# A change to a kernel

A Trainium2 kernel in Tile. Each change is traced through the code before it is run; then its result is given, and at the end why.

## The inputs

From the reference program:

~~~python
D_MODEL = 1024
BATCH = 1
SEQ = 512
DEPTH = 1
A_HEADS = 8
A_GROUPS = 2
A_HPG = A_HEADS // A_GROUPS
HEAD_DIM = 64
A_WIDTH = A_HEADS * HEAD_DIM
KV_WIDTH = A_GROUPS * HEAD_DIM
CMP_BLOCK = 32
CMP_STRIDE = 16
CMP_HIDDEN = 128
SLC_BLOCK = 64
SLC_TOP_N = 16
WINDOW = 512
Q_BLOCK = 128
ROPE_THETA = 10000.0
FORCE_SCORE = 1e30
B_HEADS = 4
B_KDIM = 128
B_VDIM = 128
B_FWIDTH = B_HEADS * B_KDIM
B_WIDTH = B_HEADS * B_VDIM
CHUNK = 64
NORM_EPS = 1e-5
IN_SPLITS = (A_WIDTH,
             6 * KV_WIDTH,
             A_HEADS * 3,
             A_WIDTH,
             B_FWIDTH,
             B_FWIDTH,
             B_WIDTH,
             B_WIDTH,
             D_MODEL,
             D_MODEL)
IN_WIDTH = sum(IN_SPLITS)
SPLIT_POINTS = tuple(int(v) for v in np.cumsum(IN_SPLITS)[:-1])
kernel_name = "nsa_hgrn2_gated_parallel_deepnorm"
_drawn_inputs = setup_inputs
def setup_inputs(seed: int = 0) -> dict:
    key = jax.random.key(seed)
    ks = jax.random.split(key, 20)
    beta = (8 * DEPTH) ** -0.25
    nrm = lambda k, shape, s: jax.random.normal(k, shape, jnp.float32) * s
    return {
        "x": nrm(ks[0], (BATCH, SEQ, D_MODEL), 1.0),
        "w_in": nrm(ks[1], (DEPTH, D_MODEL, IN_WIDTH), D_MODEL ** -0.5),
        "b_in": nrm(ks[2], (DEPTH, IN_WIDTH), 0.01),
        "pe_cmp_k": nrm(ks[3], (DEPTH, CMP_BLOCK, HEAD_DIM), 0.1),
        "w_cmp_k1": nrm(ks[4], (DEPTH, CMP_BLOCK * HEAD_DIM, CMP_HIDDEN), (CMP_BLOCK * HEAD_DIM) ** -0.5),
        "w_cmp_k2": nrm(ks[5], (DEPTH, CMP_HIDDEN, HEAD_DIM), CMP_HIDDEN ** -0.5),
        "pe_cmp_v": nrm(ks[6], (DEPTH, CMP_BLOCK, HEAD_DIM), 0.1),
        "w_cmp_v1": nrm(ks[7], (DEPTH, CMP_BLOCK * HEAD_DIM, CMP_HIDDEN), (CMP_BLOCK * HEAD_DIM) ** -0.5),
        "w_cmp_v2": nrm(ks[8], (DEPTH, CMP_HIDDEN, HEAD_DIM), CMP_HIDDEN ** -0.5),
        "hgrn_lb_logits": nrm(ks[9], (DEPTH + 1, B_FWIDTH), 0.1),
        "hgrn_norm_g": 1.0 + nrm(ks[10], (DEPTH, B_WIDTH), 0.01),
        "w_branch_a": nrm(ks[11], (DEPTH, A_WIDTH, D_MODEL), beta * A_WIDTH ** -0.5),
        "w_branch_b": nrm(ks[12], (DEPTH, B_WIDTH, D_MODEL), beta * B_WIDTH ** -0.5),
        "w_out": nrm(ks[13], (DEPTH, D_MODEL, D_MODEL), beta * D_MODEL ** -0.5),
        "ln_g": 1.0 + nrm(ks[14], (DEPTH, D_MODEL), 0.01),
        "ln_b": nrm(ks[15], (DEPTH, D_MODEL), 0.01),
    }
def setup_inputs(seed=0):
    import zlib
    import numpy as np
    out = dict(_drawn_inputs(seed))
    spreads = {}
    factors = {'b_in': 8.0,
     'pe_cmp_k': 8.0,
     'w_cmp_k1': 8.0,
     'w_cmp_k2': 8.0,
     'pe_cmp_v': 8.0,
     'w_cmp_v1': 5.123,
     'w_cmp_v2': 4.009,
     'hgrn_lb_logits': 8.0,
     'hgrn_norm_g': 8.0,
     'w_branch_a': 2.974,
     'ln_g': 5.75,
     'ln_b': 5.727}
    for name, (base, spread) in spreads.items():
        noise = np.random.default_rng([zlib.crc32(name.encode()), seed]).standard_normal(out[name].shape)
        drawn = base * np.exp(spread * noise) if base else spread * noise
        out[name] = __import__('jax').numpy.asarray(drawn.astype(out[name].dtype))
    for name, factor in factors.items():
        out[name] = (out[name] * factor).astype(out[name].dtype)
    return out
~~~

## The kernel

This version passes the check below.

~~~python
from contextlib import ExitStack
import numpy as np
import concourse.bass as bass
import concourse.tile as tile
from concourse import mybir
from concourse._compat import with_exitstack
F32 = mybir.dt.float32
F32R = mybir.dt.float32r
I32 = mybir.dt.int32
AF = mybir.ActivationFunctionType
ALU = mybir.AluOpType
AX = mybir.AxisListType
S = 512
DM = 1024
P = 128
KT = DM // P
NEG = -1.0e30
ALPHA = 2.0 ** 0.25
EPS = 1e-5
C_Q, C_KV, C_G, C_ZA, C_QB, C_F, C_I, C_ZB, C_GA, C_GB = (
    0, 512, 1280, 1304, 1816, 2328, 2840, 3352, 3864, 4888)
C_END = 5912
_COLS = {"kcmp": C_KV, "vcmp": C_KV + 128, "kslc": C_KV + 256, "v0": C_KV + 384,
         "kwin": C_KV + 512, "v1": C_KV + 640}
for _n, _c, _k in (("qb", C_QB, 4), ("q", C_Q, 4), ("zb", C_ZB, 4), ("za", C_ZA, 4),
                   ("ga", C_GA, 8), ("gb", C_GB, 8)):
    _COLS.update({"%s%d" % (_n, _i): _c + 128 * _i for _i in range(_k)})
SEQ = "kcmp vcmp kslc kwin q0 q1 v zb0 q2 zb1 q3 zb2 zb3 za0 za1 za2 za3".split()
M_TILES = ("qb0 qb1 qb2 qb3 " + " ".join(SEQ).replace(" v ", " v0 v1 ") + " "
           "ga0 gb0 ga1 gb1 ga2 gb2 ga3 gb3 ga4 gb4 ga5 gb5 ga6 gb6 ga7 gb7").split()
M_INDEX = {n: i for i, n in enumerate(M_TILES)}
NB = 4 + len(M_TILES)
NV, PV = 256 + 24, 320
BRANCH = [("b", 0), ("b", 2), ("b", 4), ("a", 0), ("a", 2), ("b", 6), ("a", 4), ("a", 6)]
def _columns(name):
    c = np.arange(_COLS[name], _COLS[name] + 128)
    if name[0] == "q" and name[1] != "b" or name[:2] == "za":
        c = _COLS[name[:-1] + "0"] + 64 * int(name[-1]) + np.r_[0:64, 256:320]
    return c
O_LB = NB
O_NG = O_LB + 8
O_PEK = O_NG + 4
O_PEV = O_PEK + 16
O_END = O_PEV + 16
K_ID, K_TRI, K_CM, K_RV, K_SM, K_COS, K_SIN, K_MASK, K_END = (
    0, 128, 256, 384, 388, 900, 1412, 1924, 2436)
D = dict(h0=8, h2=4, h3=6, h4=2, h5=8, h6=5, n0=3, n1=2, n2=10, c0=1, c1=6, c2=7, c3=7,
         r0=5, p0=5, p1=13, a0=1, a1=3, a2=1, a3=1, a4=1, a5=1, s0=14, s1=21, s2=0, s3=3)
class _Weave:
    def __init__(self):
        self.now, self.runs = 0, []
    def start(self, chain, delay=0):
        self.runs.append([chain, self.now + delay])
    def tick(self):
        for run in list(self.runs):
            if run[1] <= self.now:
                wait = next(run[0], None)
                if wait is None:
                    self.runs.remove(run)
                else:
                    run[1] = self.now + wait
        self.now += 1
    def drain(self):
        while self.runs:
            self.tick()
@with_exitstack
def layer_kernel(ctx: ExitStack, tc: tile.TileContext, xT, xn, w0, wi, wf, wv, small, brow, consts,
                 w1, w2, wbr, wout, lng, lnb, out):
    nc = tc.nc
    V, A, G = nc.vector, nc.scalar, nc.gpsimd
    class T:
        @staticmethod
        def matmul(*a, **k):
            return tc.keep_in_program_order(nc.tensor.matmul(*a, **k))
        @staticmethod
        def transpose(*a, **k):
            return tc.keep_in_program_order(nc.tensor.transpose(*a, **k))
    def dma(o, i):
        tc.keep_in_program_order(nc.sync.dma_start(o, i))
    cst = ctx.enter_context(tc.tile_pool(name="cst", bufs=1))
    strm = ctx.enter_context(tc.tile_pool(name="strm", bufs=3))
    t2 = ctx.enter_context(tc.tile_pool(name="t2", bufs=67))
    sm = ctx.enter_context(tc.tile_pool(name="sm", bufs=8))
    pa = ctx.enter_context(tc.tile_pool(name="pa", bufs=2, space=bass.MemoryType.PSUM))
    pss = ctx.enter_context(tc.tile_pool(name="pss", bufs=2, space=bass.MemoryType.PSUM))
    pst = ctx.enter_context(tc.tile_pool(name="pst", bufs=2, space=bass.MemoryType.PSUM))
    pso = ctx.enter_context(tc.tile_pool(name="pso", bufs=2, space=bass.MemoryType.PSUM))
    def T2(n=512, dt=F32):
        return t2.tile([P, n], dt, name="t2", tag="t2")
    def SM(n, name):
        return sm.tile([P, n], F32, name="sm_" + name, tag="sm")
    def PA():
        return pa.tile([P, 512], F32, name="pa", tag="pa")
    def PS():
        return pss.tile([P, 512], F32, name="pss", tag="pss")
    def PT():
        return pst.tile([P, 512], F32, name="pst", tag="pst")
    def PO():
        return pso.tile([P, 512], F32, name="pso", tag="pso")
    def dma_act(o, i):
        tc.keep_in_program_order(A.dma_start(o, i))
    def act_set(name):
        return tc.keep_in_program_order(A.preload_act_table_set(name)).ins
    def split2(src, dst_hi, dst_lo):
        A.copy(dst_hi, src)
        V.tensor_tensor(dst_lo, src, dst_hi.bitcast(F32), ALU.subtract)
    first = T2(), T2()
    halves = slice(0, 256), slice(256, 512)
    for n in halves:
        dma(first[0][:, n], xT[:, 0, n])
        dma_act(first[1][:, n], w0[0][:, n])
    act_set("sigmoid_and_others")
    zero = T2(128)
    V.memset(zero, 0.0)
    warm = PO()
    for _ in range(7):
        T.matmul(warm[:, 0:128], zero, zero, start=True, stop=True)
    sml = cst.tile([P, O_END], F32, name="sml")
    con = cst.tile([P, K_SM], F32, name="con")
    xh, xl = [], []
    fps = [PO(), PO(), PS(), PS()]
    for kt in range(KT):
        xr, wr = first if kt == 0 else (T2(), T2())
        if kt:
            dma(xr, xT[:, kt])
            dma(wr, w0[kt])
        if kt == 4:
            dma(sml, small)
        h, l, wh, wl = T2(dt=F32R), T2(dt=F32R), T2(dt=F32R), T2(dt=F32R)
        xh.append(h)
        xl.append(l)
        if kt == 0:
            for n in halves:
                A.copy(h[:, n], xr[:, n])
                tc.keep_in_program_order(V.tensor_copy(wh[:, n], wr[:, n]))
                tc.keep_in_program_order(V.tensor_tensor(l[:, n], xr[:, n], h[:, n].bitcast(F32), ALU.subtract))
                tc.keep_in_program_order(V.tensor_tensor(wl[:, n], wr[:, n], wh[:, n].bitcast(F32), ALU.subtract))
            for i, j in ((0, 0), (1, 0), (0, 1), (1, 1)):
                for a, b in ((wh, h), (wh, l), (wl, h)):
                    for m in (2 * j, 2 * j + 1):
                        T.matmul(fps[m][:, halves[i]], a[:, 128 * m:128 * m + 128], b[:, halves[i]],
                                 start=i == 0 and a is wh and b is h, stop=False)
            continue
        A.copy(h, xr)
        V.tensor_copy(wh, wr)
        V.tensor_tensor(l, xr, h.bitcast(F32), ALU.subtract)
        V.tensor_tensor(wl, wr, wh.bitcast(F32), ALU.subtract)
        for a, b in ((wh, h), (wh, l), (wl, h)):
            for m in range(4):
                T.matmul(fps[m], a[:, 128 * m:128 * m + 128], b, start=False,
                         stop=kt == KT - 1 and a is wl)
    order = M_TILES + ["br%s%d" % b for b in BRANCH]
    raws, parts = {}, {}
    def load(i):
        if i < len(order) and i not in raws:
            raws[i] = strm.tile([P, 1024], F32, name="wraw", tag="wraw")
            dma(raws[i], wf[i] if i < len(M_TILES) else wbr[i - len(M_TILES)])
    def split(i):
        if i < len(order) and i not in parts:
            hi = strm.tile([P, 1024], F32R, name="whi", tag="whi")
            lo = strm.tile([P, 1024], F32R, name="wlo", tag="wlo")
            split2(raws[i], hi, lo)
            parts[i] = hi, lo
    for i in range(3):
        load(i)
    smask, cosT, sinT, amask = [T2() for _ in range(4)]
    dma(con, consts[:, 0:K_SM])
    for i, t in enumerate((smask, cosT, sinT, amask)):
        dma(t, consts[:, K_SM + 512 * i:K_SM + 512 * i + 512])
    ident = con[:, K_ID:K_ID + 128]
    tri = con[:, K_TRI:K_TRI + 128].bitcast(I32)
    cmask = con[:, K_CM:K_CM + 128].rearrange("p (i n) -> p i n", n=32)
    rvalid = con[:, K_RV:K_RV + 4]
    def bias(m):
        return sml[:, m:m + 1]
    ones = cst.tile([P, 32], F32, name="ones")
    G.memset(ones, 1.0 / 128.0)
    hbias = cst.tile([P, NB], F32, name="hbias")
    epst = cst.tile([P, 1], F32, name="epst")
    G.memset(epst, EPS)
    V.tensor_scalar(hbias, sml[:, 0:NB], 0.5, None, ALU.mult)
    attn_sb = [T2() for _ in range(4)]
    for t in attn_sb:
        G.memset(t, 0.0)
    kcB = cst.tile([P, 64], F32, name="kcB")
    vv = cst.tile([P, 4, 2, 256], F32R, name="vv")
    asum = cst.tile([P, 4, 512], F32, name="asum")
    vcB = cst.tile([P, 4, 128], F32, name="vcB")
    G.memset(kcB, 0.0)
    G.memset(vcB, 0.0)
    split(0)
    sig_f = []
    for m in range(4):
        s = T2()
        A.activation(s, fps[m], AF.Sigmoid, bias=bias(m))
        sig_f.append(s)
    split(1)
    weave = _Weave()
    def proj(name):
        i = M_INDEX[name]
        load(i + 3)
        split(i + 2)
        hi, lo = parts[i]
        ps = PA()
        for kt in range(KT):
            if kt % 2 == 0:
                weave.tick()
            c = slice(128 * kt, 128 * kt + 128)
            T.matmul(ps, hi[:, c], xh[kt], start=kt == 0, stop=False)
            T.matmul(ps, hi[:, c], xl[kt], start=False, stop=False)
            T.matmul(ps, lo[:, c], xh[kt], start=False, stop=kt == KT - 1)
        return ps, 4 + i
    def proj_i(tt):
        c = slice(128 * tt, 128 * tt + 128)
        ps = PA()
        for kt in range(KT):
            if kt % 2 == 0:
                weave.tick()
            T.matmul(ps, xh[kt][:, c], wis[kt][0], start=kt == 0, stop=False)
            T.matmul(ps, xh[kt][:, c], wis[kt][1], start=False, stop=False)
            T.matmul(ps, xl[kt][:, c], wis[kt][0], start=False, stop=kt == KT - 1)
        v = T2()
        tc.keep_in_program_order(V.tensor_tensor(v, ps, bri, ALU.add))
        vi.append(v)
    vtail = []
    def split_vtail():
        for k in range(2):
            raw, hi, lo = T2(NV), T2(NV, F32R), T2(NV, F32R)
            dma(raw, wv[k])
            split2(raw, hi, lo)
            vtail.append((hi, lo))
    def proj_v():
        i = M_INDEX["v0"]
        load(i + 3)
        split(i + 2)
        load(i + 4)
        for tt in range(4):
            c = slice(128 * tt, 128 * tt + 128)
            ps = PA()
            for kt in range(KT):
                if kt % 4 == 0:
                    weave.tick()
                if kt < 6:
                    n = slice(PV * (kt % 3), PV * (kt % 3) + NV)
                    hi, lo = (t[:, n] for t in parts[i + kt // 3])
                else:
                    hi, lo = vtail[kt - 6]
                T.matmul(ps[:, 0:NV], xh[kt][:, c], hi, start=kt == 0, stop=False)
                T.matmul(ps[:, 0:NV], xh[kt][:, c], lo, start=False, stop=False)
                T.matmul(ps[:, 0:NV], xl[kt][:, c], hi, start=False, stop=kt == KT - 1)
            v = T2(NV)
            tc.keep_in_program_order(V.tensor_tensor(v, ps[:, 0:NV], brv, ALU.add))
            vd = vv[:, tt].rearrange("p b (g c) -> p b g c", c=64)
            v4 = v[:, 0:256].rearrange("p (b g c) -> p b g c", b=2, c=64)
            split2(v4, vd[:, :, 0:4:3], vd[:, :, 1:3])
            G.tensor_copy(gat[:, tt], v[:, 256:NV])
            vts.append(vv[:, tt])
        gates()
        split(i + 3)
    def silu_tile(name):
        ps, m = proj(name)
        s, dst = T2(), T2()
        A.activation(s, ps, AF.Sigmoid, bias=bias(m))
        V.scalar_tensor_tensor(dst, ps, bias(m), s, ALU.add, ALU.mult)
        return dst
    def evac(name):
        ps, m = proj(name)
        r = T2()
        A.activation(r, ps, AF.Identity, bias=bias(m))
        return r
    def chunks(ap):
        return ap.rearrange("p (t c s) -> p t c s", c=2, s=64)
    def transpose4(src, n=4):
        ps = PT()
        for j in range(n):
            T.transpose(ps[:, 128 * j:128 * j + 128], src[:, 128 * j:128 * j + 128], ident)
        return ps
    lbt = cst.tile([P, 8], F32, name="lbt")
    lb, oml = lbt[:, 0:4], lbt[:, 4:8]
    def lower_bounds():
        l0, l1 = sml[:, O_LB:O_LB + 4], sml[:, O_LB + 4:O_LB + 8]
        lmx, lex = SM(4, "lmx"), SM(8, "lex")
        V.tensor_tensor(lmx, l0, l1, ALU.max)
        V.tensor_tensor(lex[:, 0:4], l0, lmx, ALU.subtract)
        V.tensor_tensor(lex[:, 4:8], l1, lmx, ALU.subtract)
        A.activation(lex, lex, AF.Exp)
        V.tensor_tensor(lmx, lex[:, 0:4], lex[:, 4:8], ALU.add)
        V.reciprocal(lmx, lmx)
        V.tensor_tensor(lb, lex[:, 0:4], lmx, ALU.mult)
        V.tensor_scalar(oml, lb, -1.0, 1.0, ALU.mult, ALU.add)
    ob = [None] * 4
    klf, osq, exps, zs = {}, {}, [], {}
    ngh = cst.tile([P, 4], F32, name="ngh")
    V.tensor_scalar(ngh, sml[:, O_NG:O_NG + 4], 0.5, None, ALU.mult)
    def hgrn(h):
        k, lf = klf[h]
        b = T2()
        V.tensor_tensor_scan(b, smask, lf, 0.0, ALU.mult, ALU.add)
        bc, kc, qc = chunks(b), chunks(k), chunks(qs[h])
        bl = bc[:, :, :, 63]
        cm = SM(16, "cm").rearrange("p (w t c) -> p w t c", w=2, c=2)
        V.memset(cm[:, 0, :, 1], 0.0)
        V.tensor_copy(cm[:, 0, :, 0], bl[:, :, 0])
        V.tensor_tensor(cm[:, 1, :, 0], bl[:, :, 0], bl[:, :, 1], ALU.add)
        V.tensor_copy(cm[:, 1, :, 1], bl[:, :, 1])
        eb, e1, e2 = T2(), T2(), T2()
        for w, e in ((1, e2), (0, e1)):
            V.tensor_tensor(chunks(e), cm[:, w].unsqueeze(3).to_broadcast([P, 4, 2, 64]), bc, ALU.subtract)
        yield D["h2"]
        A.activation(e2, e2, AF.Exp)
        A.activation(e1, e1, AF.Exp)
        A.activation(eb, b, AF.Exp)
        ke = T2(256)
        kev = ke.rearrange("p (t s) -> p t s", s=64)
        A.activation(kev, bc[:, :, 0], AF.Exp, scale=-1.0)
        dlab = SM(4, "dlab")
        A.activation(dlab, cm[:, 1, :, 0], AF.Exp)
        V.tensor_tensor(e2, e2, k, ALU.mult)
        yield D["h3"]
        V.tensor_tensor(e1, e1, k, ALU.mult)
        qeM, qeo = T2(), T2(256)
        ebc, qmc = chunks(eb), chunks(qeM)
        qov = qeo.rearrange("p (t s) -> p t s", s=64)
        V.tensor_tensor(qov, qc[:, :, 1], ebc[:, :, 1], ALU.mult)
        V.tensor_tensor(kev, kev, kc[:, :, 0], ALU.mult)
        V.tensor_tensor(qmc[:, :, 0], qc[:, :, 0], ebc[:, :, 0], ALU.mult)
        V.tensor_tensor(qmc[:, :, 1], qov, ebc[:, :, 0, 63:64].to_broadcast([P, 4, 64]), ALU.mult)
        yield D["h4"]
        kMT = T2()
        ps = transpose4(e2, 3)
        A.copy(kMT[:, 0:384], ps[:, 0:384])
        pst_ = PS()
        for t in range(4):
            T.matmul(pst_[0:64, 128 * t:128 * t + 64], ke[:, 64 * t:64 * t + 64],
                     qeM[:, 128 * t:128 * t + 64], start=True, stop=True)
        for t in range(4):
            T.matmul(pst_[:, 128 * t + 64:128 * t + 128], e1[:, 128 * t:128 * t + 128],
                     qeo[:, 64 * t:64 * t + 64], start=True, stop=True)
        at = attn_sb[h]
        V.copy_predicated(at[0:64].rearrange("p (t s) -> p t s", s=128),
                          tri[0:64].unsqueeze(1).to_broadcast([64, 4, 128]),
                          pst_[0:64].rearrange("p (t s) -> p t s", s=128))
        V.copy_predicated(chunks(at[64:128])[:, :, 1],
                          tri[64:128, 64:128].unsqueeze(1).to_broadcast([64, 4, 64]),
                          chunks(pst_[64:128])[:, :, 1])
        yield D["h5"]
        while len(vi) < 4:
            yield 1
        vt = [vi[t][:, 128 * h:128 * h + 128] for t in range(4)]
        pu = PS()
        for t in range(3):
            c = slice(128 * t, 128 * t + 128)
            T.matmul(pu[:, c], kMT[:, c], vt[t], start=True, stop=True)
        st = T2()
        V.tensor_copy(st[:, 0:128], pu[:, 0:128])
        for t in (1, 2):
            c = slice(128 * t, 128 * t + 128)
            V.scalar_tensor_tensor(st[:, c], st[:, 128 * t - 128:128 * t], dlab[:, t:t + 1], pu[:, c],
                                   ALU.mult, ALU.add)
        yield D["h6"]
        po = PO()
        for t in range(4):
            c = slice(128 * t, 128 * t + 128)
            T.matmul(po[:, c], vt[t], at[:, c], start=t == 0, stop=False)
        for t in range(1, 4):
            c = slice(128 * t, 128 * t + 128)
            T.matmul(po[:, c], st[:, 128 * t - 128:128 * t], qeM[:, c], start=False, stop=t == 3)
        o, sq = T2(), T2()
        A.activation(sq, po, AF.Square)
        A.copy(o, po)
        osq[h] = o, sq
    def hgrn_norm():
        while len(osq) < 4:
            yield 1
        yield D["n0"]
        pm = PS()
        for h in range(4):
            T.matmul(pm[32 * h:32 * h + 32], ones, osq[h][1], start=True, stop=True)
        rs = T2()
        V.tensor_scalar(rs, pm, EPS, None, ALU.add)
        yield D["n1"]
        nat = act_set("natural_log_exp_and_others")
        with tc.issue_after(nat):
            A.activation(rs, rs, AF.Ln)
            A.activation(rs, rs, AF.Exp, scale=-0.5)
        exps.append(act_set("exp_and_others"))
        rms = []
        for h in range(4):
            rms.append(T2())
            for b in range(4):
                dma(rms[h][32 * b:32 * b + 32], rs[32 * h:32 * h + 32])
            yield 3
        yield D["n2"] - 9
        for h in range(4):
            while "zb%d" % h not in zs:
                yield 1
            o = osq[h][0]
            G.tensor_tensor(o, o, rms[h], ALU.mult)
            yield 2
            V.scalar_tensor_tensor(o, o, ngh[:, h:h + 1], zs["zb%d" % h], ALU.mult, ALU.mult)
            ob[h] = T2(dt=F32R), T2(dt=F32R)
            split2(o, *ob[h])
            yield 1
    def cmp_hidden(a, de):
        tt = T2()
        for g in range(2):
            for r in range(2):
                dma(tt[64 * r:64 * r + 64, 256 * g:256 * g + 256],
                            de[64 * g:64 * g + 64, 256 * r:256 * r + 256])
        mv = [T2(), T2()]
        mvv = [t.rearrange("p (j g n) -> p j g n", j=8, g=2) for t in mv]
        for t in mvv:
            G.memset(t[:, :, :, 31], 0.0)
        yield D["c0"]
        pe = sml[:, (O_PEK, O_PEV)[a]:(O_PEK, O_PEV)[a] + 16]
        ttv = tt.rearrange("p (g n e) -> p g n e", g=2, e=8)
        for jh in range(2):
            V.tensor_tensor(mvv[jh][:, :, :, 0:31], ttv[:, :, jh:jh + 31].rearrange("p g n e -> p e g n"),
                            pe[:, 8 * jh:8 * jh + 8].unsqueeze(2).unsqueeze(3).to_broadcast([P, 8, 2, 31]),
                            ALU.add)
        mvs[a] = mv
    mvs, ready = [None, None], set()
    def cmp_kv():
        yield D["c1"]
        while None in mvs:
            yield 1
        hp = PS()
        for j in range(16):
            for a in range(2):
                T.matmul(hp[64 * a:64 * a + 64, 0:128], mvs[a][j // 8][:, 64 * (j % 8):64 * (j % 8) + 64],
                         w1s[a][j // 4][:, 128 * (j % 4):128 * (j % 4) + 128], start=j == 0, stop=j == 15)
            if j == 7:
                yield 1
        he, hs = T2(128), T2(128)
        A.activation(he, hp[:, 0:128], AF.Exp, scale=-1.0)
        V.tensor_scalar(he, he, 1.0, None, ALU.add)
        V.reciprocal(he, he)
        V.tensor_tensor(hs, hp[:, 0:128], he, ALU.mult)
        yield D["c2"]
        ps = PT()
        T.transpose(ps[:, 0:128], hs, ident)
        hT = T2()
        V.tensor_copy(hT[:, 0:64], ps[:, 0:64])
        V.tensor_copy(hT[:, 64:320].rearrange("p (g r n) -> p g r n", g=2, r=4),
                      ps[:, 64:128].rearrange("p (g n) -> p g n", g=2).unsqueeze(2).to_broadcast([P, 2, 4, 32]))
        yield D["c3"]
        ps = PT()
        T.matmul(ps[:, 0:64], w2s[:, 0:128], hT[:, 0:64], start=True, stop=False)
        for g in range(2):
            T.matmul(ps[:, 64 + 64 * g:128 + 64 * g], hT[:, 64 + 128 * g:192 + 128 * g], w2s[:, 128:192],
                     start=False, stop=g == 1)
        for g in range(2):
            V.tensor_copy(kcB[64 * g:64 * g + 64, 32 * g:32 * g + 32], ps[64 * g:64 * g + 64, 32 * g:32 * g + 32])
        for g in range(2):
            for m in range(4):
                r = 32 * (2 * (m % 2) + g)
                dst, src = vcB[r:r + 32, m, 64 * g:64 * g + 64], ps[r:r + 32, 64 + 64 * g:128 + 64 * g]
                if m % 2:
                    V.tensor_copy(dst, src)
                else:
                    A.copy(dst, src)
        ready.add("cmp")
    gat = cst.tile([P, 4, 24], F32, name="gat")
    gv = gat.rearrange("p i (h b) -> p i h b", b=3)
    def gates():
        gflat = gat.rearrange("p i c -> p (i c)")
        A.activation(gflat, gflat, AF.Exp, scale=-1.0)
        V.tensor_scalar(gflat, gflat, 1.0, 2.0, ALU.add, ALU.mult)
        V.reciprocal(gflat, gflat)
        V.tensor_tensor(gv[:, :, :, 0], gv[:, :, :, 0], rvalid.unsqueeze(2).to_broadcast([P, 4, 8]), ALU.mult)
        ready.add("gates")
    def rope(raw):
        rot, r = T2(), T2()
        for b in range(4):
            dma(rot[32 * b:32 * b + 32], raw[32 * (b ^ 1):32 * (b ^ 1) + 32])
        V.tensor_tensor(r, raw, cosT, ALU.mult)
        return r, rot
    KH = [cst.tile([P, 2, 512], F32R, name="kh%d" % g) for g in range(2)]
    KL = [cst.tile([P, 2, 512], F32R, name="kl%d" % g) for g in range(2)]
    def keys(br, raw):
        r, rot = rope(raw)
        yield D["r0"]
        V.tensor_tensor(rot, rot, sinT, ALU.mult)
        for g in range(2):
            kd = T2()
            gs = slice(64 * g, 64 * g + 64)
            for b in range(2):
                V.tensor_tensor(kd[64 * b:64 * b + 64], r[gs], rot[gs], ALU.add)
            split2(kd, KH[g][:, br], KL[g][:, br])
            yield 1
        ready.add("keys%d" % br)
    QAB = {}
    def queries(m, q):
        r, rot = rope(q)
        yield D["r0"]
        V.tensor_tensor(rot, rot, sinT, ALU.mult)
        V.tensor_tensor(r, r, rot, ALU.add)
        ta, tb = T2(dt=F32R), T2(dt=F32R)
        for t, a, b in ((ta, 0, 64), (tb, 64, 0)):
            A.copy(t[a:a + 64], r[a:a + 64])
            V.tensor_tensor(t[b:b + 64], r[a:a + 64], t[a:a + 64].bitcast(F32), ALU.subtract)
        QAB[m] = ta, tb
    PTc = {}
    def cmp_probs(c):
        while "cmp" not in ready:
            yield 1
        ps = PS()
        for m in range(2):
            for i in range(4):
                T.matmul(ps[:, 128 * i + 64 * m:128 * i + 64 * m + 64],
                         qraw[2 * c + m][:, 128 * i:128 * i + 128], kcB, start=True, stop=True)
            if m == 0:
                yield 1
        s = T2()
        s4 = s.rearrange("p (i h n) -> p i h n", i=4, n=32)
        s3 = s.rearrange("p (x n) -> p x n", n=32)
        mx = SM(16, "mx")
        V.tensor_tensor(s4, ps.rearrange("p (i h n) -> p i h n", i=4, n=32),
                        cmask.unsqueeze(2).to_broadcast([P, 4, 4, 32]), ALU.add)
        V.tensor_reduce(mx, s3, AX.X, ALU.max)
        V.tensor_tensor(s3, s3, mx.unsqueeze(2).to_broadcast([P, 16, 32]), ALU.subtract)
        A.activation(s, s, AF.Exp, scale=0.125)
        yield D["p0"]
        while "gates" not in ready:
            yield 1
        V.tensor_reduce(mx, s3, AX.X, ALU.add)
        V.reciprocal(mx, mx)
        for m in range(2):
            mxm = mx.rearrange("p (i m g) -> p i m g", i=4, m=2)[:, :, m]
            V.tensor_tensor(mxm, mxm, gv.rearrange("p i (g m) b -> p i g m b", g=2)[:, :, :, 2 * c + m, 0], ALU.mult)
        V.tensor_tensor(s3, s3, mx.unsqueeze(2).to_broadcast([P, 16, 32]), ALU.mult)
        yield D["p1"]
        ps = transpose4(s)
        PTc[c] = T2()
        A.copy(PTc[c], ps)
    units = [(i, brs) for i in range(3, -1, -1) for brs in (((0,), (1,)) if i >= 2 else ((0, 1),))]
    probs, pv_at = {}, [0]
    def attn_scores():
        while not {"keys0", "keys1", "gates"} <= ready or len(QAB) < 4:
            yield 1
        for u, (i, brs) in enumerate(units):
            while u - pv_at[0] > 1:
                yield 1
            n, nb = 128 * (i + 1), len(brs)
            for ab in range(2):
                mn, den = SM(4 * nb, "mn"), SM(4 * nb, "dn")
                ts = []
                for m in range(4):
                    qst = QAB[m][ab][:, 128 * i:128 * i + 128]
                    ps = PS()
                    if nb == 1:
                        dst, kk = ps[:, 0:n], (KH[ab][:, brs[0], 0:n], KL[ab][:, brs[0], 0:n])
                    else:
                        dst = ps[:, 0:2 * n].rearrange("p (b k) -> p b k", b=2)
                        kk = (KH[ab][:, :, 0:n], KL[ab][:, :, 0:n])
                    T.matmul(dst, qst, kk[0], start=True, stop=False)
                    T.matmul(dst, qst, kk[1], start=False, stop=True)
                    p = T2()
                    for x in range(nb):
                        c, k = slice(n * x, n * x + n), slice(nb * m + x, nb * m + x + 1)
                        V.tensor_tensor_reduce(out=p[:, c], in0=ps[:, c], in1=amask[:, 512 - n:512],
                                               op0=ALU.add, op1=ALU.min, scale=-0.125, scalar=3.0e38,
                                               accum_out=mn[:, k])
                        A.activation(p[:, c], p[:, c], AF.Exp, bias=mn[:, k], scale=-1.0, accum_out=den[:, k])
                    ts.append(p)
                    yield 1
                yield D["a0"]
                V.reciprocal(den, den)
                den3 = den.rearrange("p (m b) -> p m b", b=nb)
                V.tensor_tensor(den3, den3, gv[:, i, 4 * ab:4 * ab + 4, 1 + brs[0]:1 + brs[0] + nb], ALU.mult)
                for m in range(4):
                    for x in range(nb):
                        c, k = slice(n * x, n * x + n), slice(nb * m + x, nb * m + x + 1)
                        if m % 2:
                            A.mul(ts[m][:, c], ts[m][:, c], den[:, k])
                        else:
                            V.tensor_scalar(ts[m][:, c], ts[m][:, c], den[:, k], None, ALU.mult)
                probs[u, ab] = ts
    def attn_values():
        while len(PTc) < 2:
            yield 1
        for m in range(4):
            po = PO()
            T.matmul(po, vcB[:, m], PTc[m // 2], start=True, stop=True)
            A.copy(asum[:, m], po)
            yield 1
        acc = None
        for u, (i, brs) in enumerate(units):
            n, last = 128 * (i + 1), None
            while (u, 1) not in probs or len(vts) < 4:
                yield 1
            if brs[0] == 0:
                acc = PO(), PO()
                yield D["a1"]
            def products():
                x, j, pts = last
                for ab in range(2):
                    v = vts[j][:, brs[x], 128 * ab:128 * ab + 128]
                    for k in range(2):
                        T.matmul(acc[ab], v, pts[ab][k], start=brs[x] == 0 and j == 0 and k == 0,
                                 stop=brs[x] == 1 and j == i and k == 1)
            for x in range(len(brs)):
                for j in range(i + 1):
                    pts = []
                    for ab in range(2):
                        ps = PT()
                        for m in range(4):
                            T.transpose(ps[:, 128 * m:128 * m + 128],
                                        probs[u, ab][m][:, n * x + 128 * j:n * x + 128 * j + 128], ident)
                        t = T2(dt=F32R), T2(dt=F32R)
                        split2(ps, *t)
                        pts.append(t)
                        if ab == 0:
                            yield D["a2"]
                    if last:
                        products()
                    last = x, j, pts
                    yield D["a3"]
            pv_at[0] = u + 1
            yield D["a4"]
            products()
            if brs[-1] == 1:
                o = T2()
                for ab in range(2):
                    own, other = slice(64 * ab, 64 * ab + 64), slice(64 - 64 * ab, 128 - 64 * ab)
                    A.copy(o[own], acc[ab][other])
                    V.tensor_tensor(o[own], o[own], acc[ab][own], ALU.add)
                dst = asum[:, :, 128 * i:128 * i + 128]
                G.tensor_tensor(dst, dst, o.rearrange("p (m q) -> p m q", m=4), ALU.add)
        yield D["a5"]
        for m in range(4):
            while "za%d" % m not in zs:
                yield 1
            r = asum[:, m]
            V.tensor_tensor(r, r, zs["za%d" % m], ALU.mult)
            oa[m] = T2(dt=F32R), T2(dt=F32R)
            split2(r, *oa[m])
            yield 1
    oa = [None] * 4
    vi, vts, wis = [], [], []
    bri, brv = T2(), T2(NV)
    dma(bri, brow[:, 0:512].to_broadcast([P, 512]))
    dma(brv, brow[:, 512:512 + NV].to_broadcast([P, NV]))
    qs = []
    for m in range(4):
        for kt in (2 * m, 2 * m + 1):
            raw, hi, lo = T2(), T2(dt=F32R), T2(dt=F32R)
            dma(raw, wi[kt])
            split2(raw, hi, lo)
            wis.append((hi, lo))
        qs.append(silu_tile("qb%d" % m))
    w2s = T2(192)
    w1s = [[T2() for _ in range(4)] for _ in range(2)]
    dma(w2s, w2)
    for a in range(2):
        for j in range(4):
            dma(w1s[a][j], w1[a, :, 512 * j:512 * j + 512])
    nat = act_set("natural_log_exp_and_others")
    with tc.issue_after(nat):
        lower_bounds()
        for h in range(4):
            k, lf = T2(), T2()
            fg = sig_f[h]
            V.tensor_scalar(fg, fg, oml[:, h:h + 1], lb[:, h:h + 1], ALU.mult, ALU.add)
            V.tensor_scalar(k, fg, -1.0, 1.0, ALU.mult, ALU.add)
            A.activation(lf, fg, AF.Ln)
            klf[h] = k, lf
    exps.append(act_set("exp_and_others"))
    def cmp_tile(a, name):
        ps, m = proj(name)
        de = T2()
        A.activation(de.rearrange("p (r u) -> p r u", r=2), ps.rearrange("p (u r) -> p r u", r=2),
                     AF.Identity, bias=bias(m))
        weave.start(cmp_hidden(a, de))
    qraw = []
    def q_tile(m):
        qraw.append(evac("q%d" % m))
        weave.start(queries(m, qraw[m]))
    for t in range(4):
        weave.start(hgrn(t), D["h0"])
        proj_i(t)
    for name in SEQ:
        if name[1:] == "cmp":
            cmp_tile("kv".index(name[0]), name)
            if name[0] == "v":
                weave.start(cmp_kv())
            continue
        if name[0] == "k":
            weave.start(keys(int(name == "kwin"), evac(name)))
            continue
        if name[0] == "q":
            m = int(name[1])
            if m == 0:
                split_vtail()
            q_tile(m)
            if m == 1:
                weave.start(cmp_probs(0), D["s1"])
                weave.start(hgrn_norm(), D["s2"])
            if m == 3:
                weave.start(cmp_probs(1), D["s3"])
                weave.start(attn_scores(), D["s0"])
                weave.start(attn_values())
            continue
        if name == "v":
            proj_v()
            continue
        ps, m = proj(name)
        z, t = T2(), T2()
        A.activation(z, ps, AF.Identity, bias=bias(m))
        with tc.issue_after(exps[-1]):
            A.activation(t, ps, AF.Tanh, bias=hbias[:, m:m + 1], scale=0.5)
        V.scalar_tensor_tensor(z, t, 1.0, z, ALU.add, ALU.mult)
        zs[name] = z
    gm = {}
    for i in range(8):
        for c in "ab":
            name = "g%s%d" % (c, i)
            ps, m = proj(name)
            gm[name] = T2()
            with tc.issue_after(exps[-1]):
                A.activation(gm[name], ps, AF.Tanh, bias=hbias[:, m:m + 1], scale=0.5)
    wo, woraw = [], {}
    lg, lbn = [T2(), T2()], [T2(), T2()]
    def load_out(kt):
        if kt < 8:
            woraw[kt] = [T2(), T2()]
            for hf in range(2):
                dma(woraw[kt][hf], wout[kt, :, 512 * hf:512 * hf + 512])
    def minus_mean(src, scale=1.0):
        s = SM(2, "rsum")
        for hf in range(2):
            A.activation(src[hf], src[hf], AF.Identity, scale=scale, accum_out=s[:, hf:hf + 1])
        nm = SM(1, "nm")
        V.tensor_scalar(nm, s[:, 0:1], s[:, 1:2], -1.0 / DM, ALU.add, ALU.mult)
        return nm
    def split_out(kt):
        hl = [(T2(dt=F32R), T2(dt=F32R)) for _ in range(2)]
        nm = minus_mean(woraw[kt])
        for raw, (hi, lo) in zip(woraw[kt], hl):
            A.activation(hi, raw, AF.Identity, bias=nm)
            V.scalar_tensor_tensor(lo, raw, nm, hi.bitcast(F32), ALU.add, ALU.subtract)
        wo.append(hl)
    y, rb = [], {}
    for n, (mix, m0) in enumerate(BRANCH):
        i = len(M_TILES) + n
        load(i + 3)
        split(i + 2)
        load_out(n)
        hi, lo = parts[i]
        if mix == "a" and m0 == 0:
            weave.drain()
        for m in (m0, m0 + 1):
            ps = (PA, PS)[m % 2]()
            for kt in range(4):
                if kt % 2 == 0:
                    weave.tick()
                o4 = (oa if mix == "a" else ob)[kt]
                c = slice(512 * (m - m0) + 128 * kt, 512 * (m - m0) + 128 * kt + 128)
                T.matmul(ps, hi[:, c], o4[0], start=kt == 0, stop=False)
                T.matmul(ps, hi[:, c], o4[1], start=False, stop=False)
                T.matmul(ps, lo[:, c], o4[0], start=False, stop=kt == 3)
            r = T2()
            V.scalar_tensor_tensor(r, gm["g%s%d" % (mix, m)], 1.0, ps, ALU.add, ALU.mult)
            if mix == "b":
                rb[m] = r
            else:
                V.tensor_tensor(r, r, rb[m], ALU.add)
                hl = T2(dt=F32R), T2(dt=F32R)
                split2(r, *hl)
                y.append(hl)
        if n >= 2:
            split_out(n - 2)
    split_out(6)
    split_out(7)
    for hf in range(2):
        n = slice(512 * hf, 512 * hf + 512)
        dma(lg[hf], lng[:, n].to_broadcast([P, 512]))
        dma(lbn[hf], lnb[:, n].to_broadcast([P, 512]))
    nat = act_set("sqrt_and_others")
    res = [[T2(), T2()] for _ in range(4)]
    for tt in range(4):
        for hf in range(2):
            dma(res[tt][hf], xn[128 * tt:128 * tt + 128, 512 * hf:512 * hf + 512])
        nm = minus_mean(res[tt], ALPHA)
        for hf in range(2):
            A.activation(res[tt][hf], res[tt][hf], AF.Identity, bias=nm)
    for tt in range(4):
        c = slice(128 * tt, 128 * tt + 128)
        last = tt == 3
        cuts = [(0, 0, 512), (1, 0, 256), (1, 256, 512)] if last else [(0, 0, 512), (1, 0, 512)]
        bst = SM(6 * len(cuts), "bst")
        xr = res[tt]
        bank = (PT, PO, PA, PS)[tt]
        pso_ = [bank() for _ in cuts[:2]] + ([PT()] if last else [])
        seq = [(u, kt) for u in range(len(cuts)) for kt in range(8)]
        if tt == 0:
            seq = [(u, kt) for kt in range(8) for u in range(2)]
        for u, kt in seq:
            hf, a, b = cuts[u]
            hi, lo = wo[kt][hf]
            ps = pso_[u][:, 0:b - a]
            T.matmul(ps, y[kt][0][:, c], hi[:, a:b], start=kt == 0, stop=False)
            T.matmul(ps, y[kt][0][:, c], lo[:, a:b], start=False, stop=False)
            T.matmul(ps, y[kt][1][:, c], hi[:, a:b], start=False, stop=kt == 7)
            if kt == 7:
                V.scalar_tensor_tensor(xr[hf][:, a:b], ps, 0.5, xr[hf][:, a:b], ALU.mult, ALU.add)
                V.bn_stats(bst[:, 6 * u:6 * u + 6], xr[hf][:, a:b])
                if not (last and u == 2):
                    V.tensor_tensor(xr[hf][:, a:b], xr[hf][:, a:b], lg[hf][:, a:b], ALU.mult)
        ag = SM(2, "ag")
        V.bn_aggr(ag, bst[:, 0:6 * len(cuts)])
        rs = SM(1, "rs")
        with tc.issue_after(nat):
            A.activation(rs, ag[:, 1:2], AF.Sqrt, bias=epst)
        V.reciprocal(rs, rs)
        if last:
            V.tensor_tensor(xr[hf][:, a:b], xr[hf][:, a:b], lg[hf][:, a:b], ALU.mult)
        for hf in range(2):
            V.scalar_tensor_tensor(xr[hf], xr[hf], rs[:, 0:1], lbn[hf], ALU.mult, ALU.add)
            dma(out[c, 512 * hf:512 * hf + 512], xr[hf])
def _constants():
    c = np.zeros((128, K_END), np.float32)
    p = np.arange(128)
    c[:, K_ID:K_ID + 128] = np.eye(128)
    c[:, K_TRI:K_TRI + 128] = p[:, None] <= p[None, :]
    n = np.arange(32)
    for i in range(4):
        t = 128 * i + p
        c[:, K_CM + 32 * i:K_CM + 32 * i + 32] = np.where(
            (16 * n[None, :] + 31 <= t[:, None]) & (n[None, :] < 31), 0.0, NEG)
        c[:, K_RV + i] = t >= 31
    c[:, K_SM:K_SM + 512] = np.arange(512) % 64 != 0
    inv = (np.float32(10000.0) ** (-np.arange(0, 64, 2, dtype=np.float32) / np.float32(64))).astype(np.float32)
    ang = np.arange(512, dtype=np.float32)[None, :] * inv[p % 32][:, None]
    c[:, K_COS:K_COS + 512] = np.cos(ang)
    c[:, K_SIN:K_SIN + 512] = np.sin(ang) * np.where(p % 64 < 32, -1.0, 1.0)[:, None]
    c[:, K_MASK + 384:K_MASK + 512] = np.where(p[None, :] <= p[:, None], 0.0, NEG)
    return c
def kernel(**inputs):
    import concourse.bacc as _bacc
    from concourse.bass_utils import run_bass_kernel_spmd as _run
    a = {k: np.asarray(v) for k, v in inputs.items()}
    x, w, b = a["x"][0], a["w_in"][0], a["b_in"][0]
    f32 = np.float32
    xT = np.ascontiguousarray(x.T.reshape(8, 128, 512).transpose(1, 0, 2))
    w0 = np.ascontiguousarray(w[:, C_F:C_F + 512].reshape(8, 128, 512))
    wi = np.ascontiguousarray(w[:, C_I:C_I + 512].reshape(8, 128, 512))
    wf = np.zeros((len(M_TILES), 128, 8, 128), f32)
    small = np.zeros((128, O_END), f32)
    for m in range(4):
        small[:, m] = b[C_F + 128 * m:C_F + 128 * m + 128]
    for m, name in enumerate(M_TILES):
        c = _columns(name)
        wf[m] = w[:, c].reshape(8, 128, 128).transpose(1, 0, 2)
        small[:, 4 + m] = b[c]
    cv = np.r_[C_KV + 384:C_KV + 512, C_KV + 640:C_KV + 768, C_G:C_G + 24]
    wv = w[:, cv].reshape(8, 128, NV)
    for j in range(2):
        t = wf[M_INDEX["v%d" % j]].reshape(128, 1024)
        for k in range(3):
            t[:, PV * k:PV * k + NV] = wv[3 * j + k]
    brow = np.concatenate([b[C_I:C_I + 512], b[cv]])[None]
    lbl = a["hgrn_lb_logits"]
    for r in range(2):
        small[:, O_LB + 4 * r:O_LB + 4 * r + 4] = lbl[r].reshape(4, 128).T
    small[:, O_NG:O_NG + 4] = a["hgrn_norm_g"][0].reshape(4, 128).T
    for o, n in ((O_PEK, "pe_cmp_k"), (O_PEV, "pe_cmp_v")):
        small[:, o:o + 16] = a[n][0].reshape(16, 128).T
    w1 = np.stack([a[n][0].reshape(16, 128, 128).transpose(1, 0, 2).reshape(128, 2048)
                   for n in ("w_cmp_k1", "w_cmp_v1")])
    w2 = np.concatenate([a["w_cmp_k2"][0], a["w_cmp_k2"][0], a["w_cmp_v2"][0]], axis=1)
    wb = np.stack([a["w_branch_a"][0].reshape(2, 4, 64, 1024).transpose(1, 0, 2, 3).reshape(512, 1024),
                   a["w_branch_b"][0]]).reshape(2, 4, 128, 8, 128)
    wbr = np.stack([np.concatenate([wb["ab".index(c), :, :, m + j].transpose(1, 0, 2).reshape(128, 512)
                                    for j in range(2)], axis=1) for c, m in BRANCH])
    arrays_in = dict(
        xT=xT, xn=x, w0=w0, wi=wi,
        wf=wf.reshape(len(M_TILES), 128, 1024), wv=wv[6:], small=small, brow=brow, consts=_constants(),
        w1=w1, w2=w2, wbr=wbr, wout=a["w_out"][0].reshape(8, 128, 1024),
        lng=a["ln_g"][0:1], lnb=a["ln_b"][0:1])
    nc = _bacc.Bacc("TRN2", target_bir_lowering=False, num_devices=1)
    arrays, args = {}, []
    for name, v in arrays_in.items():
        v = np.ascontiguousarray(v)
        arrays["in_%s_dram" % name] = v
        args.append(nc.dram_tensor("in_%s_dram" % name, v.shape, mybir.dt.from_np(v.dtype),
                                   kind="ExternalInput").ap())
    args.append(nc.dram_tensor("out_0_dram", (S, DM), F32, kind="ExternalOutput").ap())
    with tile.TileContext(nc) as tc:
        layer_kernel(tc, *args)
    r = _run(nc, [arrays], core_ids=[0])
    return r.results[0]["out_0_dram"].reshape(1, S, DM)
~~~

## The check

Each version is built for the chip and then run in the instruction-level simulator with its race detector on. The run must end, and the outputs must be finite and agree with the reference within bounds. A version can fail by a data race, a semaphore race, a deadlock, NaN or inf, wrong values, a read of memory that it has not written, or a refusal by the build. The simulator fills memory that was never written with NaN and refuses most reads of bytes that still belong to an earlier tile. Tile gives a tile its slot at its first write; tiles of one tag take their slots in the order in which the code first writes them, while other ready work may be reordered; a deadlock over slots is found when the kernel is built.

## Change 1, to the kernel above

~~~diff
--- before.py
+++ after.py
@@ -296,53 +296,45 @@
         k, lf = klf[h]
         b = T2()
         V.tensor_tensor_scan(b, smask, lf, 0.0, ALU.mult, ALU.add)
-        bc, kc, qc = chunks(b), chunks(k), chunks(qs[h])
+        bc, qc = chunks(b), chunks(qs[h])
         bl = bc[:, :, :, 63]
         cm = SM(16, "cm").rearrange("p (w t c) -> p w t c", w=2, c=2)
         V.memset(cm[:, 0, :, 1], 0.0)
         V.tensor_copy(cm[:, 0, :, 0], bl[:, :, 0])
         V.tensor_tensor(cm[:, 1, :, 0], bl[:, :, 0], bl[:, :, 1], ALU.add)
         V.tensor_copy(cm[:, 1, :, 1], bl[:, :, 1])
-        eb, e1, e2 = T2(), T2(), T2()
+        e1, e2 = T2(), T2()
         for w, e in ((1, e2), (0, e1)):
             V.tensor_tensor(chunks(e), cm[:, w].unsqueeze(3).to_broadcast([P, 4, 2, 64]), bc, ALU.subtract)
         yield D["h2"]
         A.activation(e2, e2, AF.Exp)
+        qx = T2()
+        A.activation(qx, e1, AF.Exp, scale=-1.0)
         A.activation(e1, e1, AF.Exp)
-        A.activation(eb, b, AF.Exp)
-        ke = T2(256)
-        kev = ke.rearrange("p (t s) -> p t s", s=64)
-        A.activation(kev, bc[:, :, 0], AF.Exp, scale=-1.0)
+        eb = T2(256)
+        ebv = eb.rearrange("p (t s) -> p t s", s=64)
+        A.activation(ebv, bc[:, :, 0], AF.Exp)
         dlab = SM(4, "dlab")
         A.activation(dlab, cm[:, 1, :, 0], AF.Exp)
         V.tensor_tensor(e2, e2, k, ALU.mult)
         yield D["h3"]
         V.tensor_tensor(e1, e1, k, ALU.mult)
-        qeM, qeo = T2(), T2(256)
-        ebc, qmc = chunks(eb), chunks(qeM)
-        qov = qeo.rearrange("p (t s) -> p t s", s=64)
-        V.tensor_tensor(qov, qc[:, :, 1], ebc[:, :, 1], ALU.mult)
-        V.tensor_tensor(kev, kev, kc[:, :, 0], ALU.mult)
-        V.tensor_tensor(qmc[:, :, 0], qc[:, :, 0], ebc[:, :, 0], ALU.mult)
-        V.tensor_tensor(qmc[:, :, 1], qov, ebc[:, :, 0, 63:64].to_broadcast([P, 4, 64]), ALU.mult)
+        V.tensor_tensor(qx, qx, qs[h], ALU.mult)
+        qeM = T2()
+        qmc = chunks(qeM)
+        V.tensor_tensor(qmc[:, :, 0], qc[:, :, 0], ebv, ALU.mult)
+        V.tensor_tensor(qmc[:, :, 1], chunks(qx)[:, :, 1], ebv[:, :, 63:64].to_broadcast([P, 4, 64]), ALU.mult)
         yield D["h4"]
         kMT = T2()
         ps = transpose4(e2, 3)
         A.copy(kMT[:, 0:384], ps[:, 0:384])
         pst_ = PS()
         for t in range(4):
-            T.matmul(pst_[0:64, 128 * t:128 * t + 64], ke[:, 64 * t:64 * t + 64],
-                     qeM[:, 128 * t:128 * t + 64], start=True, stop=True)
-        for t in range(4):
-            T.matmul(pst_[:, 128 * t + 64:128 * t + 128], e1[:, 128 * t:128 * t + 128],
-                     qeo[:, 64 * t:64 * t + 64], start=True, stop=True)
+            c = slice(128 * t, 128 * t + 128)
+            T.matmul(pst_[:, c], e1[:, c], qx[:, c], start=True, stop=True)
         at = attn_sb[h]
-        V.copy_predicated(at[0:64].rearrange("p (t s) -> p t s", s=128),
-                          tri[0:64].unsqueeze(1).to_broadcast([64, 4, 128]),
-                          pst_[0:64].rearrange("p (t s) -> p t s", s=128))
-        V.copy_predicated(chunks(at[64:128])[:, :, 1],
-                          tri[64:128, 64:128].unsqueeze(1).to_broadcast([64, 4, 64]),
-                          chunks(pst_[64:128])[:, :, 1])
+        V.copy_predicated(at.rearrange("p (t s) -> p t s", s=128), tri.unsqueeze(1).to_broadcast([P, 4, 128]),
+                          pst_.rearrange("p (t s) -> p t s", s=128))
         yield D["h5"]
         while len(vi) < 4:
             yield 1
~~~

### Trace

1. The diff, hunk by hunk, all inside `hgrn(h)`:
 - The view `kc` is dropped, and full-size `eb` is no longer taken beside `e1, e2`.
 - New `qx = T2()` is written from raw `e1` with `scale=-1.0`, before the in-place `Exp` of `e1`.
 - `eb` becomes `T2(256)`, holding `Exp` of chunk 0 of each 128-token tile. `ke`/`kev` vanish.
 - `qeo` vanishes. `qx` is multiplied by `qs[h]`, and `qeM` is formed from `ebv` and `qx`.
 - Eight score matmuls (four of K rows into 64 partitions, four into 128) become four writing `pst_[:, c]`, 128 by 128 each.
 - Two `copy_predicated` calls on parts of `at` become one over all 128 partitions and 512 columns.

2. Is `qx` read from the right contents of `e1`? The first loop writes `e1 = cm[:, 0] - b`, where `cm[:, 0, :, 0]` is `bl` of chunk 0 and `cm[:, 0, :, 1]` is 0. `A.activation(qx, e1, AF.Exp, scale=-1.0)` reads it, and `A.activation(e1, e1, AF.Exp)` then overwrites it. Tile tracks that write-after-read on the tile, so `qx` sees the exponent. In chunk 0, `qx = exp(b - bl0)`; in chunk 1, `qx = exp(b)`.

3. Algebra of the score product. After the multiplies, `e1` is `k*exp(bl0 - b_s)` in chunk 0 and `k*exp(-b_s)` in chunk 1.
 - s and t both in chunk 0: `exp(bl0 - b_s + b_t - bl0) = exp(b_t - b_s)`, the wanted decay.
 - s in chunk 0, t in chunk 1: `exp(bl0 - b_s + b_t)`, the old value.
 - s and t both in chunk 1: `exp(b_t - b_s)`, the old value.
 - s in chunk 1, t in chunk 0: `exp(-b_s + b_t - bl0)`. This block was never computed before. The old first loop wrote only `pst_[0:64, ...]` for chunk 0 columns.

4. `qeM`, used later by the state matmuls: chunk 0 is `qc * exp(b)`. Chunk 1 is `qx[:, :, 1] * ebv[:, :, 63:64]`, meaning `q*exp(b)*exp(bl0)`. Both equal the old values. `ebv` has shape [P, 4, 64], and column 63 broadcasts to [P, 4, 64]. These values are right.

5. The mask. `tri` is `p <= col`, nonzero float bits viewed as I32. For p in 64..127 and col in 0..63 it is 0, so `at` keeps the zero from `G.memset(t, 0.0)`. For p in 0..63 and col in 64..127 it is nonzero, as before. All of `pst_` is now written before the read: t = 0 writes columns 0:128, t = 1 writes 128:256, t = 2 writes 256:384, t = 3 writes 384:512, on 128 partitions. No unwritten PSUM is read.

6. PSUM accumulation: each of the four matmuls has `start=True, stop=True` on disjoint columns of one bank. The Trainium skill on PSUM says `first_mm` clears bits and not data, so clearing the bank's bits leaves finished columns intact.

7. Slots: the old code wrote `e2, e1, eb, ke, qeo, qeM` from tag `t2`; the new one writes `e2, e1, qx, eb, qeM`. That is one fewer tile of the same slot size, and no older tile is kept longer. `k` and `qs[h]` are still last read around `h3`. Growth is negative, so the space question ends here.

8. Operands: the `Exp` calls are SBUF to SBUF on ScalarE. The vector multiplies use SBUF tiles starting at partition 0. `copy_predicated` has one PSUM data input and SBUF mask and destination. The fp32 matmul with 128 moving columns stays inside one bank.

9. Magnitude of the new block from step 3. How large can `-b_s + b_t - bl0` get? At the corner s = 127, t = 0 of a tile, it is minus the sum of `lf` over tokens 1..63 of chunk 0 plus tokens 0..63 of chunk 1, about 127 terms. `lf = Ln(lb + (1-lb)*sigmoid(f))`. `f` has spread about 1, because `x` has spread 1 and `w_in` has `D_MODEL ** -0.5`; its bias spread is 0.08.

10. `hgrn_lb_logits` has spread 0.1 times factor 8.0, or 0.8, so `l0 - l1` has spread about 1.13 and `lb` is its sigmoid. Over 512 channels the lowest `lb` is near 0.03. There, with f at -1.73, 0 and 1.73 weighted 1/6, 2/3, 1/6, `lf` is -1.74, -0.66, -0.16, with mean about -0.76. Times 127 that is an exponent near 96, with a spread of about 5 from tokens and about 5 from the bias. At `lb` = 0.08 the mean is about -0.69, giving about 87.

11. fp32 overflows above `exp(88.7)`. About 1 percent of channels lie below `lb` = 0.07, some five or six of 512, each tried in four tiles with many (s, t) pairs near the corner. The factors `q` and `k` remove only about 1 to 2 from the exponent. Some products in the masked block therefore overflow.

12. Do the factors themselves overflow? Each spans at most one chunk: about 48 on average in a low channel and perhaps 60 at the extreme, so `exp(60)` is about 1e26 and finite. The overflow arises only in the PE product, written to `pst_[64:128]`, chunk 0 columns. `q` is a silu and takes both signs, so +inf or -inf appears.

13. Did the old code meet this? Its chunk 0 columns used `ke` and `qeM` on one chunk only, with exponent at most about 60. Its chunk 1 columns had `bl0 - b_s <= 0` or a one-chunk difference. It never formed a two-chunk positive exponent.

14. Does the inf reach the output? `copy_predicated` selects, and the mask is 0 over the whole block, so `at` stays 0 there. If it is a pure select, the final values stay finite and correct. The inf or NaN nevertheless exists in PSUM and is read as an operand, which counts as non-finite on the way.

15. Weighing: order, slots, mask and algebra all hold. The one fault is the masked cross block, whose exponent spans two chunks and passes fp32's range for the widened logits. It depends on data, not on schedule. The forecast is inf or NaN in the score matmul; the remaining doubt is that the mask discards it before any output.

Verdict before the run: it produces NaN or inf (chance of passing: 17 in 100).

### Result

The version produced NaN or inf.

~~~text
NonfiniteError: pss_818 has 93 nonfinite elements, 0.14190673828125%
~~~

## Trying a fix

Step 11 found it: the masked block of step 9 overflows. `pss_818` is likely `pst_`; 93 of its 128 × 512 elements make 0.14190673828125%. A repair must leave that block uncomputed and unread: one reference per tile cannot bound it, and masking comes after the matmul.

~~~diff
--- before.py
+++ after.py
@@ -331,9 +331,16 @@
         pst_ = PS()
         for t in range(4):
-            c = slice(128 * t, 128 * t + 128)
-            T.matmul(pst_[:, c], e1[:, c], qx[:, c], start=True, stop=True)
+            T.matmul(pst_[0:64, 128 * t:128 * t + 64], e1[:, 128 * t:128 * t + 64],
+                     qx[:, 128 * t:128 * t + 64], start=True, stop=True)
+        for t in range(4):
+            T.matmul(pst_[:, 128 * t + 64:128 * t + 128], e1[:, 128 * t:128 * t + 128],
+                     qx[:, 128 * t + 64:128 * t + 128], start=True, stop=True)
         at = attn_sb[h]
-        V.copy_predicated(at.rearrange("p (t s) -> p t s", s=128), tri.unsqueeze(1).to_broadcast([P, 4, 128]),
-                          pst_.rearrange("p (t s) -> p t s", s=128))
+        V.copy_predicated(at[0:64].rearrange("p (t s) -> p t s", s=128),
+                          tri[0:64].unsqueeze(1).to_broadcast([64, 4, 128]),
+                          pst_[0:64].rearrange("p (t s) -> p t s", s=128))
+        V.copy_predicated(chunks(at[64:128])[:, :, 1],
+                          tri[64:128, 64:128].unsqueeze(1).to_broadcast([64, 4, 64]),
+                          chunks(pst_[64:128])[:, :, 1])
         yield D["h5"]
         while len(vi) < 4:
~~~

Every remaining positive exponent spans at most one chunk, as with the old `ke`. The unwritten lower block is not read, and `at` keeps its zeros there. The eight matmuls use the output regions of the passing kernel; `ke` and `qeo` stay gone, so slots do not grow. The remaining risk is that a single-chunk factor in `qx` loses range or accuracy, which the old `ke` risked equally. Chance of passing: 93 in 100.

The patched version passed the check.

The run confirms that the patched version passes the check; it was not run on a chip. It proves the two edits together, the score matmuls and the `copy_predicated` calls, neither alone. The "must" of the try is too strict: by the same arithmetic, a repair that computes the block but keeps it finite, for example with zeros in place of the chunk 1 keys for the chunk 0 columns, would also avoid the overflow; that was not run. The patch cures the fault: the two-chunk product is no longer formed. It gives up the change's merged score matmul and single `copy_predicated`, going back to eight and two, but keeps `qx`, the half-size `eb` and the removal of `ke` and `qeo`.

## Why change 1 failed

The deciding rule is fp32 range, taken from the code's arithmetic: two finite factors can have a product that is not finite, and a mask applied after the matmul comes too late to prevent it. Before the change the chunk 0 columns were written on partitions 0 to 63 alone, so the two-chunk block did not exist.

On a chip the bad block likely does no harm: `tri` is 0 there and `copy_predicated` would leave `at` at its memset zero. That is not run.

The trace in hindsight. The forecast was right. Steps 3 and 9 decided it: the newly computed block and its 127-term exponent; steps 10 and 11 put numbers on it, and both hold when recounted. The result settles the doubt of steps 14 and 15: the check objects to the tile itself, whether or not the mask discards the block. The removal of 1 to 2 by `q` and `k` in step 11 was an estimate, and so were the channel statistics; no run shows which channels overflowed. The patched version passes with that block left out, which bears the cause out.

To carry over. When separate score matmuls are merged into one that also computes blocks a mask later discards, bound the product's exponent over those blocks with the actual input spreads, since two finite factors can overflow together before the mask is applied.
